# A change to a kernel

A Trainium2 kernel in raw Bass. Each change is traced through the code before it is run; then its result is given, and at the end why.

## The inputs

From the reference program:

~~~python
D_MODEL = 1024
BATCH = 1
SEQ = 256
DEPTH = 1
DEC_BATCH = 8
DEC_SEQ = 1
PAST_LEN = 2048
PAGE_SIZE = 128
GLA_HEADS = 4
GLA_KEY_WIDTH = D_MODEL // 2
GLA_VAL_WIDTH = D_MODEL
GLA_DK = GLA_KEY_WIDTH // GLA_HEADS
GLA_DV = GLA_VAL_WIDTH // GLA_HEADS
GLA_GATE_RANK = 16
GLA_GATE_TAU = 16.0
GLA_CHUNK = 64
RG_WIDTH = D_MODEL
RG_BLOCKS = 8
RG_BLOCK_W = RG_WIDTH // RG_BLOCKS
CONV_W = 4
RG_C = 8.0
N_BRANCH = 2
N_IN = 2 * GLA_KEY_WIDTH + 2 * GLA_VAL_WIDTH + GLA_GATE_RANK + RG_WIDTH + N_BRANCH * D_MODEL
N_EXPERTS = 32
TOP_K = 4
D_EXPERT = D_MODEL
SWIGLU_LIMIT = 7.0
SWIGLU_ALPHA = 1.702
MOE_BLOCK = 128
DEEPNORM_ALPHA = (2.0 * DEPTH) ** 0.25
DEEPNORM_BETA = (8.0 * DEPTH) ** -0.25
LN_EPS = 1e-5
kernel_name = 'gla_rglru_moe_deepnorm_step'
~~~

The reference program's inputs, by name, type and shape:

~~~text
x_prompt: float32 [1, 256, 1024]
x_sample: float32 [8, 1, 1024]
state_gla: float32 [1, 8, 4, 128, 256]
state_rglru: float32 [1, 8, 1024]
state_conv: float32 [1, 8, 3, 1024]
ln1_g: float32 [1, 1024]
ln1_b: float32 [1, 1024]
w_in: float32 [1, 1024, 6160]
gla_w_a2: float32 [1, 16, 512]
gla_b_a: float32 [1, 512]
gla_norm_g: float32 [1, 1024]
rg_conv_w: float32 [1, 4, 1024]
rg_conv_b: float32 [1, 1024]
rg_w_a: float32 [1, 8, 128, 128]
rg_b_a: float32 [1, 1024]
rg_w_x: float32 [1, 8, 128, 128]
rg_b_x: float32 [1, 1024]
rg_lambda: float32 [1, 1024]
b_merge: float32 [1, 2048]
w_branch: float32 [1, 2, 1024, 1024]
w_o: float32 [1, 1024, 1024]
ln2_g: float32 [1, 1024]
ln2_b: float32 [1, 1024]
router_w: float32 [1, 1024, 32]
router_b: float32 [1, 32]
moe_w_gu: float32 [1, 32, 1024, 2048]
moe_b_gu: float32 [1, 32, 2048]
moe_w_down: float32 [1, 32, 1024, 1024]
moe_b_down: float32 [1, 32, 1024]
~~~

## The kernel

This version passes the check below. Parts that the changes do not touch are left out, as marked.

~~~python
from contextlib import ExitStack
import concourse.bass as bass
from concourse import mybir
F32 = mybir.dt.float32
BF16 = mybir.dt.bfloat16
F32R = mybir.dt.float32r
I32 = mybir.dt.int32
ALU = mybir.AluOpType
ACT = mybir.ActivationFunctionType
AX_X = mybir.AxisListType.X
P = 128
D = 1024
NB = D // P
SEQ, DEC = 256, 8
T = SEQ + DEC
H, DK, DV = 4, 128, 256
CH = 64
NCH = SEQ // CH
RANK = 16
CW = 4
CIN = CW - 1 + SEQ + DEC * CW
COUT = CIN - (CW - 1)
E = 32
SPLITS = 3
CAP = 64
PAIRS = E // 2
PASSES = -(-T // CAP)
MIDDLE = 5
F = D
ALPHA = 2.0 ** 0.25
EPS = 1e-5
LIMIT, SWISH = 7.0, 1.702
TILES = [(0, P), (P, P), (2 * P, DEC)]
NT = len(TILES)
FAR = 4096.0
WCOL = 256
SLOT = NB * T
PACK = {}
# ... lines 39 to 44 left out
NPACK = _at
OUT_CONVP, OUT_CONVS, OUT_HP, OUT_HS = 0, 24, 24 + 192, 24 + 192 + 8
NOUT = OUT_HS + NB * DEC
# ... lines 48 to 61 left out
def build(nc, xT, w_in, w_branch, w_o, gla_w_a2, rg_w_a, rg_w_x, state_gla, pack, b_gu, ln2_g, ln2_b,
# ... lines 63 to 70 left out
    def add_tiles(name, matrix, col, blocks):
        for b in range(0, blocks, 2):
            tiles.append((name, b, matrix, col + b * P))
# ... lines 74 to 85 left out
    NSPLIT = len(split_jobs)
    NX = NSPLIT - 3 * NB
    split_of = {n: p for p, n in enumerate(split_jobs)}
    M0 = split_of["m0"]
    with ExitStack() as ctx:
        def sb(name, shape, dt=F32):
            return ctx.enter_context(nc.sbuf_tensor(name, shape, dt))
        def ps(name, shape):
            return ctx.enter_context(nc.psum_tensor(name, shape, F32))
        def sem(name):
            return ctx.enter_context(nc.semaphore(name))
# ... lines 97 to 103 left out
        WB = NB * P
# ... lines 105 to 116 left out
        def slot(i, first=0, size=SLOT):
            return arena[:, i * SLOT + first:i * SLOT + first + size]
        def blocks(ap, n):
            return ap.rearrange("p (n t) -> p n t", n=n)
        HALF = H * T
# ... lines 122 to 152 left out
        ln2 = gu_w[:, 0, :].rearrange("p (a n) -> p a n", a=2)
# ... lines 154 to 157 left out
        HF = F // 2
# ... lines 159 to 162 left out
        swT = x_flat[:, D + 768:D + 768 + T]
# ... lines 164 to 170 left out
        y2 = slot(0, 0, NT * D).rearrange("p (t n) -> p t n", t=NT)
        consts = sb("consts", [P, NPACK])
        def con(name):
            a, w = PACK[name]
            return consts[:, a:a + w]
# ... lines 176 to 178 left out
        before = sb("before", [P, P])
# ... lines 180 to 204 left out
        rs1 = sb("rs1", [P, 2, NT])
# ... lines 206 to 216 left out
        QD = D // 4
# ... lines 218 to 228 left out
        NRX = (PASSES + 1) * E
# ... lines 230 to 239 left out
        GATE, UP, DOWN, ACTT = (pool4[:, i, :] for i in range(4))
        GATH, SCAT, SCAT2 = ub, ob, ub
        GATE1, UP1 = ob[:, 0, :], ob[:, 1, :]
        MID = [ob[:, 0, :], ob[:, 1, :], ub[:, 0, :], ub[:, 1, :]]
        FIN = [[ub[:, 0, :], ub[:, 1, :]], [ob[:, 0, :], ob[:, 1, :]]]
        FIND, SUMD = DOWN[:, 0:QD], GATE[:, 0:2]
        DOWN_EVEN, DOWN_LAST = GATE, [UP[:, 0:QD], ACTT[:, 0:QD]]
# ... lines 247 to 255 left out
        warm_set, pads_set = sem("warm_set"), sem("pads_set")
        ln2_in, rb_in, bdn_in = (sem(n) for n in ("ln2_in", "rb_in", "bdn_in"))
        dst_in = [sem(f"dst_in{i}") for i in range(4)]
        dst_out = [sem(f"dst_out{i}") for i in range(4)]
        stored = sem("stored")
        stored_early = sem("stored_early")
        pool_c = sem("pool_c")
# ... lines 263 to 270 left out
        o_var, o_std, o_norm = (sem(n) for n in ("o_var", "o_std", "o_norm"))
        y_stat, y_var, y_std, y_rs, y_norm = (sem(n) for n in ("y_stat", "y_var", "y_std", "y_rs", "y_norm"))
        pick0 = sem("pick0")
        cdw_done, gath0, xg0_act, xg0_dve = (sem(n) for n in ("cdw_done", "gath0", "xg0_act", "xg0_dve"))
        mid_full, mid_read, yacc_set = sem("mid_full"), sem("mid_read"), sem("yacc_set")
        lg_done, ex_done, sel_done, flag_done = (sem(n) for n in ("lg_done", "ex_done", "sel_done", "flag_done"))
        small_done = sem("small_done")
        gu_in = [sem(f"gu_in{k}") for k in range(NB // 2)]
        dn_even_in = [sem(f"dn_even_in{q}") for q in range(NB // 4)]
        dn_odd_in = [sem(f"dn_odd_in{i}") for i in range(3)]
        dn_one_in = sem("dn_one_in")
        dn_cols_in = [[sem(f"dn_cols_in{s}{i}") for i in range(2)] for s in range(2)]
        cols_done = sem("cols_done")
        gu_used, dn_used = sem("gu_used"), sem("dn_used")
        braw_in, b3_step, oh_ready = sem("braw_in"), sem("b3_step"), sem("oh_ready")
        eo_last = [sem(f"eo_last{i}") for i in range(2)]
        dec_rows, dec_sums, dec_var, dec_std, dec_done, ln2d_in = (
            sem(n) for n in ("dec_rows", "dec_sums", "dec_var", "dec_std", "dec_done", "ln2d_in"))
        lgt_full, lgt_read = sem("lgt_full"), sem("lgt_read")
        swt_last, last_full, scat_last = (sem(n) for n in ("swt_last", "last_full", "scat_last"))
        act_tr, actt_ready = sem("act_tr"), sem("actt_ready")
        picked, wpicked = sem("picked"), sem("wpicked")
        gath_done, xg_ready = sem("gath_done"), sem("xg_ready")
        gu_read, gclip, sig_done, act_ready = (sem(n) for n in ("gu_read", "gclip", "sig_done", "act_ready"))
        eo_ready, scat_done, scat_read = (sem(n) for n in ("eo_ready", "scat_done", "scat_read"))
        y2_var, y2_std, y2_done, tail = (sem(n) for n in ("y2_var", "y2_std", "y2_done", "tail_step"))
        def bank(name):
            return pool4[:, job[name] % 4, :]
        def open_job(eng, name):
            i = job[name]
            if i >= 4:
                eng.wait_ge(drained[i % 4], i // 4)
        def wait_filled(eng, name):
            eng.wait_ge(filled[job[name] % 4], job[name] // 4 + 1)
        def wait_drained(eng, name):
            eng.wait_ge(drained[job[name] % 4], job[name] // 4 + 1)
        fl = lambda name: filled[job[name] % 4]
        dr = lambda name: drained[job[name] % 4]
        def raw_block(p):
            i, half = tile_of[split_jobs[p]]
            return ring[:, i % 4, :, half * P:(half + 1) * P]
        def wait_raw(eng, p):
            i = tile_of[split_jobs[p]][0]
            eng.wait_ge(tile_in[i % 4], 16 * (i // 4 + 1))
        class Steps:
            def __init__(self, eng, s):
                self.eng, self.s, self.n, self.base = eng, s, 0, 0
            def done(self, ins):
                ins.then_inc(self.s, 1)
                self.n += 1
            def settle(self):
                self.eng.wait_ge(self.s, self.base + self.n)
        def moe_loops(eng, body, amid=None, last=PAIRS - 1):
            with eng.Fori(1, MIDDLE if amid else PAIRS // 2) as pair:
                body(pair, pair)
            if amid:
                amid()
                with eng.Fori(MIDDLE, PAIRS // 2) as pair:
                    body(pair, pair)
            eng.wait_ge(flag_done, 1)
            over = eng.value_load(flag[0:1, 0:1], min_val=0, max_val=1)
            with eng.If(over == 1):
                with eng.Fori(0, PASSES - 1) as turn:
                    with eng.Fori(PAIRS // 2, PAIRS - 1) as pair:
                        body(turn * PAIRS + pair, pair)
                    body(turn * PAIRS + (PAIRS - 1), PAIRS - 1)
                    with eng.Fori(0, PAIRS // 2) as pair:
                        body(turn * PAIRS + PAIRS + pair, pair)
            rest = over * ((PASSES - 1) * PAIRS)
            with eng.Fori(PAIRS // 2, last) as pair:
                body(rest + pair, pair)
            return rest + last
        block = ctx.enter_context(nc.Block())
        @block.sync
        def _(sp):
            def load_gu(k, e):
                rows = w_gu[0, e, k // 2 * 2 * P:(k // 2 + 1) * 2 * P, :].rearrange("(p a) n -> p a n", a=2)
                sp.dma_start(gu_w[:, k, :], rows[:, k % 2, :]).then_inc(gu_in[k // 2], 16)
            def load_two(k, e):
                sp.dma_start(gu_w[:, 2 * k:2 * k + 2, :], w_gu[0, bass.ds(e, 1), 2 * k * P:(2 * k + 2) * P, :]
                             .rearrange("e (p a) n -> (e p) a n", a=2)).then_inc(gu_in[k], 16)
            def down_rows(e, q):
                return w_down[0, bass.ds(e, 1), 4 * q * P:(4 * q + 4) * P, :].rearrange("e (p a) n -> (e p) a n", a=4)
            def load_even(q, e):
                sp.dma_start(dn_w[:, 4 * q:4 * q + 4, :], down_rows(e, q)).then_inc(dn_even_in[q], 16)
            def load_first(i):
                own = slice(i % 2 * 2, i % 2 * 2 + 2)
                sp.dma_start(dn_w[:, 2 * i:2 * i + 2, :], down_rows(0, i // 2)[:, own, :]).then_inc(dn_even_in[i // 2], 16)
            def load_odd(i, e):
                rows = (down_rows(e, 0), down_rows(e, 1)[:, 0:2, :], down_rows(e, 1)[:, 2:4, :])[i]
                sp.dma_start(dn_odd[i], rows).then_inc(dn_odd_in[i], 16)
            def load_one(half):
                own = slice(2 * half, 2 * half + 2)
                sp.dma_start(dn_odd[0][:, own, :], down_rows(1, 0)[:, own, :]
                             ).then_inc((dn_odd_in[0], dn_one_in)[half], 16)
            def load_x(half):
                own = slice(4 * half, 4 * half + 4)
                sp.dma_start(x_raw[:, own, :], xT[:, own, :]).then_inc(x_landed[half], 16)
# ... lines 369 to 419 left out
            def next_gu(n, e):
                for k in range(NB // 2):
                    sp.wait_ge(gu_used, n * NB + 2 * k + 2 - NB)
                    load_two(k, e)
            def next_dn(n, e, odd):
                for i, used in enumerate((4, 6, 8) if odd else (4, 8)):
                    sp.wait_ge(dn_used, n * NB + used - 2 * NB)
                    (load_odd if odd else load_even)(i, e)
            def body(it, pair):
                for j in range(2):
                    e = j if pair is PAIRS - 1 else pair * 2 + 2 + j
                    next_gu(it * 2 + 2 + j, e)
                    next_dn(it * 2 + 2 + j, e, j)
# ... lines 433 to 440 left out
            next_dn(n, E - 2, 0)
            sp.wait_ge(dn_used, n * NB + 4 - NB)
            load_odd(0, E - 1)
            sp.wait_ge(dn_used, n * NB)
            for s in range(2):
                for i in range(2):
                    cols = slice(s * HF, (s + 1) * HF)
                    sp.dma_start(dn_odd[1 + i][:, :, cols], down_rows(E - 1, 1)[:, 2 * i:2 * i + 2, cols]
                                 ).then_inc(dn_cols_in[s][i], 16)
            sp.wait_ge(gu_used, (n + 1) * NB + 1)
            for i, row in enumerate((ln2_g, ln2_b)):
                sp.dma_start(ln2[:, i, :], row.partition_broadcast(P).rearrange("p a e -> p (a e)")).then_inc(ln2_in, 16)
            sp.wait_ge(y2_done, 1)
            sp.dma_start(y_prompt[0, 0:P, :], y2[:, 0, :]).then_inc(stored, 16)
            for s in range(2):
                cols = slice(s * HF, (s + 1) * HF)
                sp.wait_ge(y2_done, s + 2)
                sp.dma_start(y_prompt[0, P:SEQ, cols], y2[:, 1, cols]).then_inc(stored, 16)
            sp.wait_ge(stored, 16 * 7)
        @block.gpsimd
        def _(pool):
            g = nc.gpsimd
            g.memset(ident[:, :], 0.0).then_inc(pool_c, 1)
            g.memset(keep[:, :], 1.0).then_inc(pool_c, 1)
            g.iota(iota[:, :], pattern=[[1, CAP]], base=0, channel_multiplier=0,
                   allow_small_or_imprecise_dtypes=True).then_inc(pool_c, 1)
            pool.wait_ge(pool_c, 4)
            g.affine_select(out=ident[:, :], in_=ident[:, :], compare_op=ALU.not_equal, fill=1.0, base=0,
                            pattern=[[-1, P]], channel_multiplier=1).then_inc(pool_c, 1)
            g.affine_select(out=before[:, :], in_=ones[:, :], compare_op=ALU.is_gt, fill=0.0, base=0,
                            pattern=[[1, P]], channel_multiplier=-1).then_inc(pool_c, 1)
# ... lines 472 to 496 left out
            def state_load(b):
                i = b % 4
                pool.wait_ge(dst_out[i], 16)
                pool.dma_start(dstate[i].rearrange("p (h v) -> p h v", h=H),
                               state_gla[0, b].rearrange("h p v -> p h v")).then_inc(dst_in[i], 16)
# ... lines 502 to 519 left out
            pool.dma_start(bdn, b_down[0]).then_inc(bdn_in, 16)
            wait_drained(pool, f"wo{NB - 1}")
            pool.wait_ge(cdw_done, 3)
            g.tensor_copy(yacc, affine[:, NB:2 * NB].unsqueeze(2).to_broadcast([P, NB, T])).then_inc(yacc_set, 1)
            pool.wait_ge(stored_early, 32)
            for i in range(4):
                pool.wait_ge(dst_out[i], 32)
            for j in range(4):
                for i, row in enumerate((ln2_g, ln2_b)):
                    pool.dma_start(ln2d[32 * j:32 * j + DEC, i, :],
                                   row[:, j * QD:(j + 1) * QD].partition_broadcast(DEC).rearrange("p a e -> p (a e)")
                                   ).then_inc(ln2d_in, 16)
        @block.tensor
        def _(pe):
            mm = nc.tensor.matmul
            def project(name, stage=0):
                p = split_of[name]
                pe.wait_ge(w_hi, p + 1)
                if p:
                    pe.wait_ge(w_lo, p + 1)
                open_job(pe, name)
                h, l = wh[p % SPLITS], wl[p % SPLITS]
                if p == 0:
                    for k in range(NB):
                        pe.wait_ge(x_lo, k + 1)
                        for i in range(2):
                            mm(bank(name)[:, 0:T], h[:, k, :], operands[0][i][k], start=(k == 0 and i == 0), stop=False)
                    pe.wait_ge(w_lo, 1)
                    for k in range(NB):
                        last = mm(bank(name)[:, 0:T], l[:, k, :], xh[:, k, :], start=False, stop=(k == NB - 1))
                    last.then_inc(fl(name), 1)
                    return
                for k in range(NB):
                    if name in ("b10", "b00", "wo0"):
                        pe.wait_ge(x_lo, stage * NB + k + 1)
                    high, low = (part[k] for part in operands[stage % 2])
                    mm(bank(name)[:, 0:T], h[:, k, :], high, start=(k == 0), stop=False)
                    mm(bank(name)[:, 0:T], h[:, k, :], low, start=False, stop=False)
                    last = mm(bank(name)[:, 0:T], l[:, k, :], high, start=False, stop=(k == NB - 1))
                last.then_inc(fl(name), 1)
            def turn(name, pieces):
                open_job(pe, name)
                for out, in_ in pieces:
                    rows = in_.shape[0]
                    last = nc.tensor.transpose(out, in_, ident[0:rows, 0:rows])
                last.then_inc(fl(name), 1)
# ... lines 566 to 609 left out
            def turn_decode(name, pieces):
                open_job(pe, name)
                for j, col, in_ in pieces:
                    last = mm(bank(name)[32 * j:32 * j + DEC, col:col + P], in_, ident[:, :], start=True, stop=True)
                last.then_inc(fl(name), 1)
# ... lines 615 to 629 left out
            def place(h, p0):
                q0_ = p0 if h < 2 else CH - p0
                return ob[q0_:q0_ + CH, h // 2, (h % 2) * DV:(h % 2 + 1) * DV]
            def intra(t):
                for h in range(2):
                    for p0 in (0, CH):
                        for head in (h, h + 2):
                            rows = slice(p0, p0 + CH)
                            mm(place(head, p0), scs[rows, 2 * head + t, :], vtok[rows, t, head * DV:(head + 1) * DV],
                               start=(h == 0), stop=True, skip_group_check=True)
            def inter(c, state):
                cols = slice(c * CH, (c + 1) * CH)
                for h in range(2):
                    for head in (h, h + 2):
                        last = mm(place(head, c % 2 * CH), qe[:, head, cols], state[:, head, :], start=False, stop=True,
                                  skip_group_check=True)
                return last
            def update(t, pair):
                for h in (2 * pair, 2 * pair + 1):
                    for i in range(2):
                        rows = slice(i * CH, (i + 1) * CH)
                        last = mm(ub[:, i, (h % 2) * DV:(h % 2 + 1) * DV], kdt[rows, t, h * DK:(h + 1) * DK],
                                  vtok[rows, t, h * DV:(h + 1) * DV], start=True, stop=True)
                last.then_inc(u_full, 1)
# ... lines 654 to 713 left out
            def logits(half):
                for k in range(4 * half, 4 * half + 4):
                    wait_drained(pe, f"wo{k}")
                for j in range(4):
                    k = 4 * half + j
                    last = mm(ob[32 * j:32 * j + E, 0, 0:T], router_w[:, k, :], yT[:, k, :], start=(half == 0),
                              stop=(half == 1), skip_group_check=True)
                return last
            def turn_y(s):
                for t, (first, rows) in enumerate(TILES):
                    name = f"yt{t}{s}"
                    turn(name, [(bank(name)[0:rows, c * P:(c + 1) * P], yT[:, 4 * s + c, first:first + rows])
                                for c in range(4)])
            def keep_clock(count):
                for i in range(count):
                    mm(ub[:, 1, 0:T], ident[:, :], consts[:, 0:T], start=True, stop=True)
# ... lines 730 to 756 left out
            def gather(half, then):
                for t, (first, rows) in ((2, TILES[2]), (0, TILES[0]), (1, TILES[1])):
                    pe.wait_ge(*{2: (pick0, 1), 0: (pick0, 2), 1: (picked, 1)}[t])
                    for c in range(4):
                        n = 4 * half + c
                        last = mm(GATH[:, half, c * P:(c + 1) * P], ytok[0:rows, t, n // 2 * 2 * P + n % 2:(n // 2 + 1) * 2 * P:2],
                                  pick[0:rows, t, :],
                                  start=(t == 2 and c == 0), stop=(t == 1), skip_group_check=True)
                last.then_inc(then, 1)
            def turn_weights(done, out=SCAT[:, 0, :]):
                for t, (first, rows) in enumerate(TILES):
                    last = nc.tensor.transpose(out[:, first:first + rows], wpick[0:rows, t, :],
                                               ident[0:rows, 0:rows])
                last.then_inc(done, 1)
# ... lines 771 to 773 left out
            def final_rows(out, s, first, rows):
                for c in range(4):
                    mm(out[:, c * P:(c + 1) * P], yacc[:, 4 * s + c, first:first + rows], ident[:, :],
                       start=(c == 0), stop=False, is_transpose=True)
            def quarters(gate, up):
                return [((gate, up)[f // 2][f % 2 * CAP:(f % 2 + 1) * CAP, :], slice(f * HF, (f + 1) * HF))
                        for f in range(4)]
            def turn_act(n):
                pe.wait_ge(act_ready, n + 1)
                for c in range(4):
                    last = nc.tensor.transpose(ACTT[:, c * P:(c + 1) * P],
                                               act_s[:, c * P:(c + 1) * P], ident[:, :])
                last.then_inc(act_tr, 1)
            def down(n, it, odd, out=DOWN, act_rows=act_t, own=range(NB), first=False):
                pe.wait_ge(actt_ready, n + 1)
                if out is DOWN:
                    pe.wait_ge(eo_ready, n + 1)
                for k in own:
                    place, row = odd_blocks[k]
                    if odd:
                        pe.wait_ge(dn_odd_in[place], it * 16 + 16)
                        if first and k == 2:
                            pe.wait_ge(dn_one_in, 16)
                    else:
                        pe.wait_ge(dn_even_in[k // 4], it * 16 + 32)
                    block = dn_odd[place][:, row, :] if odd else dn_w[:, k, :]
                    for s in range(2):
                        last = mm(out[s * CAP:(s + 1) * CAP, :], act_rows[:, k % 4, k // 4 * CAP:(k // 4 + 1) * CAP],
                                  block[:, s * HF:(s + 1) * HF], start=(k == 0), stop=(k == NB - 1))
                    last.then_inc(dn_used, 1)
            def expert_bias(n):
                pe.wait_ge(gu_read, n + 1)
                pe.wait_ge(oh_ready, n + 1)
                for out, cols in quarters(GATE, UP):
                    mm(out, oh[:, :], b3[:, cols], start=True, stop=False)
# ... lines 809 to 839 left out
            def amid():
                banks = iter(range(2 * NB + 1))
                def mid_bank():
                    m = next(banks)
                    if m >= 4:
                        pe.wait_ge(mid_read, m - 3)
                    return MID[m % 4]
# ... lines 847 to 862 left out
                pe.wait_ge(mid_read, 2 * NB + 1)
            def up_products(n, j, blocks_):
                for k in blocks_:
                    pe.wait_ge(gu_in[k // 2], n * 16 + 32)
                    for out, cols in quarters(GATE, UP):
                        last = mm(out, xg[:, k, j * CAP:(j + 1) * CAP], gu_w[:, k, cols],
                                  start=False, stop=(k == NB - 1))
                    last.then_inc(gu_used, 1)
            def add_former(it):
                pe.wait_ge(eo_ready, it * 2 + 1)
                for d in range(4):
                    if d == 2:
                        expert_bias(it * 2 + 1)
                        turn_act(it * 2)
                    pe.wait_ge(scat_read, it * 5 - 3 + max(d - 1, 0))
                    for x in range(2):
                        last = mm((SCAT, SCAT2)[d % 2][:, x, 0:T], eo[:, (2 * d + x) * P:(2 * d + x + 1) * P],
                                  swT, start=True, stop=True)
                    last.then_inc(scat_done, 1)
            def body(it, pair):
                n = it * 2
                pe.wait_ge(xg_ready, it)
                expert_bias(n)
                up_products(n, 0, range(NB))
                add_former(it)
                down(n, it, 0)
                up_products(n + 1, 1, range(NB))
                pe.wait_ge(picked, it + 2)
                pe.wait_ge(scat_read, it * 5 + 1)
                gather(0, gath_done)
                turn_act(n + 1)
                gather(1, gath_done)
                pe.wait_ge(wpicked, it + 1)
                turn_weights(scat_done)
                down(n + 1, it, 1)
            def last_pair(it):
                n = it * 2
                pe.wait_ge(xg_ready, it)
                expert_bias(n)
                up_products(n, 0, range(NB))
                pe.wait_ge(scat_read, it * 5 - 3)
                for t in range(2):
                    for s in range(2):
                        final_rows(FIN[t][s], s, t * P, P)
                pe.wait_ge(eo_ready, it * 2 + 1)
                for c in range(NB):
                    row, col = c // 2 * 32, c % 2 * P
                    mm(FIND[row:row + DEC, col:col + P], yacc[:, c, SEQ:T], ident[:, :],
                       start=(c % 2 == 0), stop=False, skip_group_check=True)
                expert_bias(n + 1)
                turn_act(n)
                for t in range(2):
                    for s in range(2):
                        sum_rows(t, s, False)
                for q in range(4):
                    sum_decode(q, False)
                up_products(n + 1, 1, range(4))
                pe.wait_ge(wpicked, it + 1)
                pe.wait_ge(actt_ready, n + 1)
                turn_weights(scat_last, ACTT)
                up_products(n + 1, 1, range(4, NB))
                pe.wait_ge(gclip, n + 2)
                down(n, it, 0, out=DOWN_EVEN, own=range(4))
                pe.wait_ge(swt_last, 1)
                turn_act(n + 1)
                down(n, it, 0, out=DOWN_EVEN, own=range(4, NB))
                pe.wait_ge(gu_read, n + 3)
                pe.wait_ge(actt_ready, n + 2)
                pe.wait_ge(dn_odd_in[0], it * 16 + 16)
                for k in range(4):
                    for s in range(2):
                        last_cols(k, s)
                for i in range(2):
                    pe.wait_ge(dn_cols_in[0][i], 16)
                    for k in (4 + 2 * i, 5 + 2 * i):
                        last = last_cols(k, 0)
                last.then_inc(cols_done, 1)
                pe.wait_ge(dn_cols_in[1][0], 16)
                for k in (4, 5):
                    last_cols(k, 1)
                pe.wait_ge(eo_ready, n + 2)
                pe.wait_ge(eo_last[0], 2)
                for t in range(2):
                    sum_rows(t, 0, True).then_inc(last_full, 1)
                pe.wait_ge(dn_cols_in[1][1], 16)
                for k in (6, 7):
                    last = last_cols(k, 1)
                last.then_inc(cols_done, 1)
                for q in range(2):
                    sum_decode(q, True)
                pe.wait_ge(eo_last[1], 2)
                for t in range(2):
                    sum_rows(t, 1, True).then_inc(last_full, 1)
                for q in range(2, 4):
                    last = sum_decode(q, True)
                last.then_inc(last_full, 1)
            def sum_rows(t, s, stop):
                return mm(FIN[t][s], swT[:, t * P:(t + 1) * P], eo[:, s * HF:(s + 1) * HF], start=False, stop=stop)
            def sum_decode(q, stop):
                return mm(FIND[32 * q:32 * q + DEC, :], swT[:, SEQ:T], eo[:, q * QD:(q + 1) * QD],
                          start=False, stop=stop, skip_group_check=True)
            def last_cols(k, s):
                place, row = odd_blocks[k]
                for x in range(2):
                    first = s * HF + x * QD
                    last = mm(DOWN_LAST[s][x * CAP:(x + 1) * CAP, :], act_last[:, k % 4, k // 4 * CAP:(k // 4 + 1) * CAP],
                              dn_odd[place][:, row, first:first + QD], start=(k == 0), stop=(k == NB - 1))
                return last
# ... lines 971 to 975 left out
        def _(sc):
            me = Steps(sc, act)
            a = nc.scalar.activation
            def high_part(p):
                if p >= NSPLIT:
                    return
                if p >= SPLITS:
                    wait_filled(sc, split_jobs[p - SPLITS])
                wait_raw(sc, p)
                nc.scalar.copy(wh[p % SPLITS][:, :, :], raw_block(p)).then_inc(w_hi, 1)
            def after(name):
                high_part(split_of[name] + SPLITS)
            def high_operand(k, src, stage):
                nc.scalar.copy(operands[stage % 2][0][k], src[:, k, :]).then_inc(x_hi, 1)
            def evict(name, dst, then, scale=None):
                wait_filled(sc, name)
                if scale is None:
                    nc.scalar.copy(dst, bank(name)[:, 0:T]).then_inc(dr(name), 1)
                else:
                    nc.scalar.mul(dst, bank(name)[:, 0:T], scale).then_inc(dr(name), 1)
                high_part(then)
# ... lines 997 to 1041 left out
            def rg_exps(blocks_):
                for n in blocks_:
                    a(decay[:, n, :], rgate[:, n, :], ACT.Exp, scale=sp_[:, 3, n:n + 1]).then_inc(rg_exp, 1)
            def rg_tanhs(blocks_):
                for n in blocks_:
                    a(rgate[:, n, :], rgate[:, n, :], ACT.Tanh, scale=sp_[:, 4, n:n + 1]).then_inc(rg_exp, 1)
# ... lines 1048 to 1076 left out
            def merge_gate(n):
                wait_filled(sc, f"m{n}")
                dst = mgla[:, n, :] if n < NB else mrg[:, n - NB, :]
                a(dst, bank(f"m{n}")[:, 0:T], ACT.Sigmoid, bias=con("b_merge")[:, n:n + 1]).then_inc(dr(f"m{n}"), 1)
                after(f"m{n}")
# ... lines 1082 to 1138 left out
            sc.wait_ge(y_var, 1)
            a(rs1[:, 0, :], rs1[:, 0, :], ACT.Sqrt).then_inc(y_std, 1)
            sc.wait_ge(y_rs, 1)
            for n in range(NB):
                wait_drained(sc, f"yt{n % NT}1")
            for t, (first, rows) in enumerate(TILES):
                a(ytok[0:rows, t, :], ytok[0:rows, t, :], ACT.Identity, bias=nmr[0:rows, t:t + 1],
                  scale=rs1[0:rows, 1, t:t + 1]).then_inc(y_norm, 1)
            def take(n, view):
                return a(xg[:, n, :], view, ACT.Identity, bias=con("ln1_b2")[:, n:n + 1], scale=con("ln1_g2")[:, n:n + 1])
# ... lines 1149 to 1154 left out
            def sigmoid(n):
                sc.wait_ge(gclip, n + 1)
                a(sbuf_, gbuf, ACT.Sigmoid, scale=SWISH).then_inc(sig_done, 1)
            def turned_act(n, act_rows=act_t):
                sc.wait_ge(act_tr, n + 1)
                nc.scalar.copy(act_rows, ACTT.rearrange("p (c s) -> p c s", c=4)).then_inc(actt_ready, 1)
            def gathered(it):
                for b in range(NB):
                    if b % 4 == 0:
                        sc.wait_ge(gath_done, it * 2 + 1 + b // 4)
                    last = take(b, GATH[:, b // 4, b % 4 * P:(b % 4 + 1) * P])
                last.then_inc(xg_ready, 1)
            def output_rows(n, j):
                sc.wait_ge(dn_used, n * NB + NB)
                for s in range(2):
                    last = nc.scalar.copy(eo[j * CAP:(j + 1) * CAP, s * HF:(s + 1) * HF], DOWN[s * CAP:(s + 1) * CAP, :])
                last.then_inc(eo_ready, 1)
            def body(it, pair):
                for j in range(2):
                    n = it * 2 + j
                    sigmoid(n)
                    turned_act(n)
                    if j == 1:
                        gathered(it)
                    sc.wait_ge(scat_done, it * 5)
                    output_rows(n, j)
# ... lines 1181 to 1190 left out
            turned_act(n)
            sigmoid(n + 1)
            turned_act(n + 1, act_last)
            sc.wait_ge(dn_used, n * NB + NB)
            for s in range(2):
                last = nc.scalar.copy(eo[0:CAP, s * HF:(s + 1) * HF], DOWN_EVEN[s * CAP:(s + 1) * CAP, :])
            last.then_inc(eo_ready, 1)
            for s in range(2):
                sc.wait_ge(cols_done, s + 1)
                nc.scalar.copy(eo[CAP:2 * CAP, s * HF:s * HF + QD], DOWN_LAST[s][0:CAP, :]).then_inc(eo_last[s], 1)
            sc.wait_ge(y2_var, 1)
            a(rs1[:, 0, 0:2], rs1[:, 0, 0:2], ACT.Sqrt).then_inc(y2_std, 1)
            sc.wait_ge(dec_var, 1)
            a(rsd[:, 1:2], rsd[:, 1:2], ACT.Sqrt).then_inc(dec_std, 1)
            sc.wait_ge(dec_done, 1)
            for j in range(4):
                sc.dma_start(y_sample.rearrange("b s d -> (b s) d")[:, j * QD:(j + 1) * QD], yd[32 * j:32 * j + DEC, :]
                             ).then_inc(stored, 16)
        @block.vector
        def _(v):
            me = Steps(v, dve)
            V = nc.vector
            stt, tt, ts = V.scalar_tensor_tensor, V.tensor_tensor, V.tensor_scalar
            def low_operand(k, src, stage):
                v.wait_ge(x_hi, stage * NB + k + 1)
                high, low = operands[stage % 2]
                tt(low[k], src[:, k, :], high[k], ALU.subtract).then_inc(x_lo, 1)
            def late_part(p):
                if p >= NSPLIT:
                    return
                v.wait_ge(w_hi, p + 1)
                tt(wl[p % SPLITS][:, :, :], raw_block(p), wh[p % SPLITS][:, :, :], ALU.subtract).then_inc(w_lo, 1)
# ... lines 1223 to 1320 left out
            me.settle()
            stt(root, root, 1.0, rgate, ALU.add, ALU.mult).then_inc(rg_root, 1)
            late_part(25)
            late_part(26)
            h0 = blocks(con("h0"), NB)
            me.done(V.memset(mx[:, :, :], 0.0))
            def g_gate(n):
                v.wait_ge(gsig, n + 1)
                stt(gT[:, n, :], bank(f"g{n}")[:, 0:T], con("norm_g")[:, n:n + 1], gT[:, n, :], ALU.mult, ALU.mult
                    ).then_inc(dr(f"g{n}"), 1)
            def scan(n):
                return V.tensor_tensor_scan(hs[:, n, 0:SEQ], decay[:, n, 0:SEQ], igate[:, n, 0:SEQ], 0.0,
                                            ALU.mult, ALU.add)
# ... lines 1334 to 1380 left out
            def k_row(b):
                ts(km[:, b % 2, :], kdec, dmask[:, b:b + 1], None, ALU.mult).then_inc(km_done, 1)
# ... lines 1383 to 1386 left out
            for t in range(2):
                for pair in range(2):
                    at = 8 * t + 4 * pair
                    v.wait_ge(u_full, 2 * t + pair + 1)
                    for h in (2 * pair, 2 * pair + 1):
                        u = ub[:, 0, (h % 2) * DV:(h % 2 + 1) * DV]
                        if t:
                            stt(Se[:, h, :], Sg[:, h, :], ebl[:, h, 2:3], u, ALU.mult, ALU.add).then_inc(s_done, 1)
                        else:
                            V.tensor_copy(Se[:, h, :], u).then_inc(s_done, 1)
# ... lines 1397 to 1399 left out
                    for h in (2 * pair, 2 * pair + 1):
                        u = ub[:, 1, (h % 2) * DV:(h % 2 + 1) * DV]
                        c = 2 * t + 1
                        stt(Sg[:, h, :], Se[:, h, :], ebl[:, h, c:c + 1], u, ALU.mult, ALU.add).then_inc(s_done, 1)
                    for m in ((0,), (1, 2), (3,), (4, 5, 6, 7))[2 * t + pair]:
                        late_part(M0 + SPLITS + m)
                        if t and pair:
                            low_operand(m - 4, hs, 1)
            def norm_stats(tiles_):
                me.settle()
                for t in tiles_:
                    rows = TILES[t][1]
                    for h in range(H):
                        me.done(V.bn_aggr(mv[0:rows, t, h, :], st[0:rows, t, h, :]))
                me.settle()
                a, b, rows = tiles_[0], tiles_[-1] + 1, TILES[tiles_[0]][1]
                ts(rs[0:rows, 0, a * H:b * H].rearrange("p (t h) -> p t h", h=H), mv[0:rows, a:b, :, 1], EPS, None, ALU.add
                   ).then_inc(o_var, 1)
# ... lines 1418 to 1447 left out
            def normalise(t, h):
                o = otok[:, t, h * DV:(h + 1) * DV]
                return ts(o, o, mv[:, t, h, 0:1], rs[:, 1, t * H + h:t * H + h + 1], ALU.subtract, ALU.mult)
            def norm_stats_decode():
                me.done(V.bn_stats(st[:, 2, 0, :], odec))
                me.settle()
                me.done(V.bn_aggr(mv[:, 2, 0, :], st[:, 2, 0, :]))
                me.settle()
                ts(rs[:, 0, 2 * H:2 * H + 1], mv[:, 2, 0, 1:2], EPS, None, ALU.add).then_inc(o_var, 1)
# ... lines 1457 to 1499 left out
            for n in range(NB):
                wait_filled(v, f"wo{n}")
                stt(yT[:, n, :], x_res[:, n, :], ALPHA, bank(f"wo{n}")[:, 0:T], ALU.mult, ALU.add).then_inc(dr(f"wo{n}"), 1)
                late_part(split_of[f"wo{n}"] + SPLITS)
                if n == 0:
# ... lines 1505 to 1523 left out
            me.settle()
            ts(rs1[:, 0, :], mv1[:, :, 1], EPS, None, ALU.add).then_inc(y_var, 1)
            v.wait_ge(y_std, 1)
            me.done(V.reciprocal(rs1[:, 1, :], rs1[:, 0, :]))
            me.settle()
            stt(nmr[:, :], mv1[:, :, 0], -1.0, rs1[:, 1, :], ALU.mult, ALU.mult).then_inc(y_rs, 1)
            wait_filled(v, "lg")
            for t, (first, rows) in enumerate(TILES):
# ... lines 1532 to 1564 left out
            def choose(first):
                tt(pick.rearrange("p t (j c) -> p t j c", j=2), iota4,
                   rankx[:, :, first].unsqueeze(3).to_broadcast([P, NT, 2, CAP]), ALU.is_equal).then_inc(picked, 1)
            for i, t in enumerate((2, 0, 1)):
                tt(pick[:, t, :].rearrange("p (j c) -> p j c", j=2), iota[:, :].unsqueeze(1).to_broadcast([P, 2, CAP]),
                   rankx[:, t, 0:2].unsqueeze(2).to_broadcast([P, 2, CAP]), ALU.is_equal
                   ).then_inc(picked if i == 2 else pick0, 1)
            V.reduce_max(red[:, 0, 0:1], bank("rk")[:, NT * E:(NT + 1) * E], AX_X).then_inc(dr("rk"), 1)
            V.memset(rs[0:1, 1, 0:1], 0.0).then_inc(gu_read, 1)
            V.memset(rs[0:1, 1, 1:2], 0.0).then_inc(scat_read, 1)
            v.wait_ge(pool_c, 15)
            def one_hot(first):
                ts(oh[:, :], which[:, :], eid[:, first], None, ALU.is_equal).then_inc(oh_ready, 1)
# ... lines 1578 to 1591 left out
            me.settle()
            me.done(V.reciprocal(red[:, 3, :], red[:, 1, :]))
            me.settle()
            me.done(tt(wtx[:, :, 0:E], ex[:, :, :], red[:, 3, :].unsqueeze(2).to_broadcast([P, NT, E]), ALU.mult))
# ... lines 1596 to 1599 left out
            def turned_weights(it):
                v.wait_ge(scat_done, it * 5 + 1)
                V.tensor_copy(swT, SCAT[:, 0, 0:T]).then_inc(scat_read, 1)
            def add_scattered(it):
                v.wait_ge(scat_read, it * 5 - 3)
                for d in range(4):
                    v.wait_ge(scat_done, it * 5 - 3 + d)
                    y = yacc[:, 2 * d:2 * d + 2, :]
                    tt(y, y, (SCAT, SCAT2)[d % 2][:, :, 0:T], ALU.add).then_inc(scat_read, 1)
            def weights_of(own):
                tt(wpick.rearrange("p t (j c) -> p t j c", j=2), pick.rearrange("p t (j c) -> p t j c", j=2),
                   wtx[:, :, own].unsqueeze(3).to_broadcast([P, NT, 2, CAP]), ALU.mult).then_inc(wpicked, 1)
            def clip(n, gate, up):
                v.wait_ge(gu_used, n * NB + NB)
                ts(gbuf, gate, LIMIT, None, ALU.min).then_inc(gclip, 1)
                ts(ubuf, up, LIMIT, -LIMIT, ALU.min, ALU.max).then_inc(gu_read, 1)
            def activate(n):
                v.wait_ge(gclip, n + 1)
                v.wait_ge(gu_read, n + 2)
                me.done(stt(tbuf, ubuf, 1.0, gbuf, ALU.add, ALU.mult))
                me.settle()
                v.wait_ge(sig_done, n + 1)
                tt(act_s.rearrange("s (a p) -> s a p", a=4), tbuf.rearrange("s (p a) -> s a p", a=4),
                   sbuf_.rearrange("s (p a) -> s a p", a=4), ALU.mult).then_inc(act_ready, 1)
            def amid():
                m = iter(range(2 * NB + 1))
                def mid_bank():
                    i = next(m)
                    v.wait_ge(mid_full, i + 1)
                    return MID[i % 4]
                V.tensor_copy(wT, mid_bank()[0:E, 0:T]).then_inc(mid_read, 1)
                for n in range(NB):
                    stt(yacc[:, n, :], mid_bank()[:, 0:T], affine[:, n:n + 1], yacc[:, n, :], ALU.mult, ALU.add
                        ).then_inc(mid_read, 1)
                v.wait_ge(mid_read, NB + 1)
# ... lines 1635 to 1637 left out
            def body(it, pair, final=False):
                me.n, me.base = 0, it * STEP + base
                for j in range(2):
                    n = it * 2 + j
                    e = pair * 2 + j
                    clip(n, GATE, UP)
                    if not (final and j == 1):
                        one_hot(slice(e + 1, e + 2) if final else bass.ds(e + 1, 1))
                    activate(n)
                    if j == 1 and not final:
                        turned_weights(it)
                    if j == 0:
                        if not final:
                            add_scattered(it)
                        weights_of(slice(E - 2, E) if final else bass.ds(pair * 2, 2))
                        if final:
                            v.wait_ge(scat_last, 1)
                            V.tensor_copy(swT, ACTT[:, 0:T]).then_inc(swt_last, 1)
                        else:
                            v.wait_ge(wpicked, it + 1)
                            v.wait_ge(gath_done, it * 2)
                            choose(bass.ds(it * 2 + 2, 2))
                assert me.n == STEP, me.n
            STEP = 2
            base = me.n
            me.n, me.base = 0, base
            clip(0, GATE, UP)
            one_hot(slice(1, 2))
            activate(0)
            weights_of(slice(0, 2))
            v.wait_ge(wpicked, 1)
            choose(slice(2, 4))
            clip(1, GATE1, UP1)
            one_hot(slice(2, 3))
            activate(1)
            turned_weights(0)
            assert me.n == STEP, me.n
            v.wait_ge(yacc_set, 1)
            at = moe_loops(v, body, amid)
            body(at, PAIRS - 1, final=True)
            me.s, me.n, me.base = tail, 0, 0
            def last_rows(s):
                v.wait_ge(cols_done, s + 1)
                V.tensor_copy(eo[CAP:2 * CAP, s * HF + QD:(s + 1) * HF], DOWN_LAST[s][CAP:2 * CAP, :]).then_inc(eo_last[s], 1)
            def stats(t, s):
                v.wait_ge(last_full, 2 * s + t + 1)
                me.done(V.bn_stats(st1[:, t, s, :], FIN[t][s]))
            def centre(t):
                for s in range(2):
                    cols = slice(s * HF, (s + 1) * HF)
                    me.done(stt(y2[:, t, cols], FIN[t][s], mv1[:, t, 0:1], ln2[:, 0, cols], ALU.subtract, ALU.mult))
            last_rows(0)
            stats(0, 0)
# ... lines 1691 to 1696 left out
                me.done(V.bn_aggr(mv1[:, t, :], st1[:, t, :, :].rearrange("p a b -> p (a b)")))
            me.settle()
            ts(rs1[:, 0, 0:2], mv1[:, 0:2, 1], EPS, None, ALU.add).then_inc(y2_var, 1)
            v.wait_ge(last_full, 5)
            me.done(V.bn_stats(std[:, :], FIND))
            me.settle()
            me.done(V.bn_aggr(mvd[:, :], std[:, :]))
            me.settle()
            stt(mvd[:, 1:2], mvd[:, 0:1], mvd[:, 0:1], mvd[:, 1:2], ALU.mult, ALU.add).then_inc(dec_rows, 1)
            v.wait_ge(ln2_in, 32)
            centre(0)
            v.wait_ge(y2_std, 1)
            me.done(V.reciprocal(rs1[:, 1, 0:2], rs1[:, 0, 0:2]))
            v.wait_ge(dec_sums, 1)
            me.done(V.tensor_copy(rsd[:, 0:1], SUMD[:, 0:1]))
            me.settle()
            me.done(stt(rsd[:, 1:2], rsd[:, 0:1], rsd[:, 0:1], SUMD[:, 1:2], ALU.mult, ALU.subtract))
            stt(y2[:, 0, :], y2[:, 0, :], rs1[:, 1, 0:1], ln2[:, 1, :], ALU.mult, ALU.add).then_inc(y2_done, 1)
            me.settle()
            ts(rsd[:, 1:2], rsd[:, 1:2], -1.0, EPS, ALU.mult, ALU.add).then_inc(dec_var, 1)
            v.wait_ge(ln2d_in, 16 * 8)
            me.done(stt(yd, FIND, rsd[:, 0:1], ln2d[:, 0, :], ALU.subtract, ALU.mult))
            centre(1)
            v.wait_ge(dec_std, 1)
            me.done(V.reciprocal(rsd[:, 2:3], rsd[:, 1:2]))
            me.settle()
            stt(yd, yd, rsd[:, 2:3], ln2d[:, 1, :], ALU.mult, ALU.add).then_inc(dec_done, 1)
            for s in range(2):
                cols = slice(s * HF, (s + 1) * HF)
                stt(y2[:, 1, cols], y2[:, 1, cols], rs1[:, 1, 1:2], ln2[:, 1, cols], ALU.mult, ALU.add).then_inc(y2_done, 1)
_NAMES = ("xT", "w_in", "w_branch", "w_o", "gla_w_a2", "rg_w_a", "rg_w_x", "state_gla", "pack", "moe_b_gu",
          "ln2_g", "ln2_b", "router_b", "moe_w_gu", "moe_w_down", "moe_b_down")
_OUTS = (("y_prompt", (1, SEQ, D)), ("y_sample", (DEC, 1, D)), ("gla_prompt", (1, 1, H, DK, DV)),
         ("gla_sample", (1, DEC, H, DK, DV)), ("small", (P, NOUT)))
def kernel(**inputs):
    import numpy as np
    import concourse.bacc as bacc
    from concourse.bass_utils import run_bass_kernel_spmd as run
    x = {k: np.asarray(v) for k, v in inputs.items()}
    def channels(a):
        a = np.moveaxis(a, -1, 0)
        a = a.reshape((-1, P) + a.shape[1:])
        return np.moveaxis(a, 1, 0)
    def in_twos(a):
        return np.ascontiguousarray(np.moveaxis(a.reshape(NB // 2, P, 2), 1, 0)).reshape(P, NB)
# ... lines 1742 to 1753 left out
    x["xT"] = channels(tokens)
    nc = bacc.Bacc("TRN2", target_bir_lowering=False, num_devices=1)
    arrays, args = {}, []
    for name in _NAMES:
        a = np.ascontiguousarray(x[name])
        arrays[f"in_{name}"] = a
        args.append(nc.dram_tensor(f"in_{name}", a.shape, mybir.dt.from_np(a.dtype), kind="ExternalInput").ap())
    for name, shape in _OUTS:
        args.append(nc.dram_tensor(f"out_{name}", shape, F32, kind="ExternalOutput").ap())
# ... lines 1763 to 1765 left out
    def rows(a, inner):
        a = a.reshape((P, NB) + inner)
        return np.moveaxis(a, (1, 0), (-2, -1)).reshape(inner + (D,))
# ... lines 1769 to 1775 left out
~~~

## The check

Each version is built for the chip and then run in the instruction-level simulator with its race detector on. The run must end, and the outputs must be finite and agree with the reference within bounds. A version can fail by a data race, a semaphore race, a deadlock, NaN or inf, wrong values, a read of memory that it has not written, or a refusal by the build. The simulator fills memory that was never written with NaN and refuses most reads of bytes that still belong to an earlier tile.

## Change 1, to the kernel above

~~~diff
--- before.py
+++ after.py
@@ -280,7 +280,8 @@
         dn_odd_in = [sem(f"dn_odd_in{i}") for i in range(3)]
         dn_one_in = sem("dn_one_in")
         dn_cols_in = [[sem(f"dn_cols_in{s}{i}") for i in range(2)] for s in range(2)]
-        cols_done = sem("cols_done")
+        cols_done, y2_rs, y2_last = sem("cols_done"), sem("y2_rs"), sem("y2_last")
+        y2_scaled = sem("y2_scaled")
         gu_used, dn_used = sem("gu_used"), sem("dn_used")
         braw_in, b3_step, oh_ready = sem("braw_in"), sem("b3_step"), sem("oh_ready")
         eo_last = [sem(f"eo_last{i}") for i in range(2)]
@@ -450,13 +451,12 @@
             sp.wait_ge(gu_used, (n + 1) * NB + 1)
             for i, row in enumerate((ln2_g, ln2_b)):
                 sp.dma_start(ln2[:, i, :], row.partition_broadcast(P).rearrange("p a e -> p (a e)")).then_inc(ln2_in, 16)
-            sp.wait_ge(y2_done, 1)
-            sp.dma_start(y_prompt[0, 0:P, :], y2[:, 0, :]).then_inc(stored, 16)
-            for s in range(2):
-                cols = slice(s * HF, (s + 1) * HF)
-                sp.wait_ge(y2_done, s + 2)
-                sp.dma_start(y_prompt[0, P:SEQ, cols], y2[:, 1, cols]).then_inc(stored, 16)
-            sp.wait_ge(stored, 16 * 7)
+            for t, done in ((0, y2_done), (1, y2_last)):
+                for s in range(2):
+                    cols = slice(s * HF, (s + 1) * HF)
+                    sp.wait_ge(done, s + 1)
+                    sp.dma_start(y_prompt[0, t * P:(t + 1) * P, cols], y2[:, t, cols]).then_inc(stored, 16)
+            sp.wait_ge(stored, 16 * 8)
         @block.gpsimd
         def _(pool):
             g = nc.gpsimd
@@ -529,6 +529,11 @@
                     pool.dma_start(ln2d[32 * j:32 * j + DEC, i, :],
                                    row[:, j * QD:(j + 1) * QD].partition_broadcast(DEC).rearrange("p a e -> p (a e)")
                                    ).then_inc(ln2d_in, 16)
+            pool.wait_ge(ln2_in, 32)
+            for s in range(2):
+                cols = slice(s * HF, (s + 1) * HF)
+                pool.wait_ge(y2_scaled, s + 1)
+                g.tensor_tensor(y2[:, 0, cols], y2[:, 0, cols], ln2[:, 1, cols], ALU.add).then_inc(y2_done, 1)
         @block.tensor
         def _(pe):
             mm = nc.tensor.matmul
@@ -911,16 +916,16 @@
                        start=(c % 2 == 0), stop=False, skip_group_check=True)
                 expert_bias(n + 1)
                 turn_act(n)
-                for t in range(2):
-                    for s in range(2):
-                        sum_rows(t, s, False)
                 for q in range(4):
                     sum_decode(q, False)
-                up_products(n + 1, 1, range(4))
+                for s in range(2):
+                    sum_rows(0, s, False)
+                up_products(n + 1, 1, range(NB))
+                for s in range(2):
+                    sum_rows(1, s, False)
                 pe.wait_ge(wpicked, it + 1)
                 pe.wait_ge(actt_ready, n + 1)
                 turn_weights(scat_last, ACTT)
-                up_products(n + 1, 1, range(4, NB))
                 pe.wait_ge(gclip, n + 2)
                 down(n, it, 0, out=DOWN_EVEN, own=range(4))
                 pe.wait_ge(swt_last, 1)
@@ -948,12 +953,10 @@
                 for k in (6, 7):
                     last = last_cols(k, 1)
                 last.then_inc(cols_done, 1)
-                for q in range(2):
-                    sum_decode(q, True)
                 pe.wait_ge(eo_last[1], 2)
                 for t in range(2):
                     sum_rows(t, 1, True).then_inc(last_full, 1)
-                for q in range(2, 4):
+                for q in range(4):
                     last = sum_decode(q, True)
                 last.then_inc(last_full, 1)
             def sum_rows(t, s, stop):
@@ -1200,6 +1203,10 @@
                 nc.scalar.copy(eo[CAP:2 * CAP, s * HF:s * HF + QD], DOWN_LAST[s][0:CAP, :]).then_inc(eo_last[s], 1)
             sc.wait_ge(y2_var, 1)
             a(rs1[:, 0, 0:2], rs1[:, 0, 0:2], ACT.Sqrt).then_inc(y2_std, 1)
+            sc.wait_ge(y2_rs, 1)
+            for s in range(2):
+                cols = slice(s * HF, (s + 1) * HF)
+                nc.scalar.mul(y2[:, 0, cols], y2[:, 0, cols], rs1[:, 1, 0:1]).then_inc(y2_scaled, 1)
             sc.wait_ge(dec_var, 1)
             a(rsd[:, 1:2], rsd[:, 1:2], ACT.Sqrt).then_inc(dec_std, 1)
             sc.wait_ge(dec_done, 1)
@@ -1650,10 +1657,7 @@
                         if not final:
                             add_scattered(it)
                         weights_of(slice(E - 2, E) if final else bass.ds(pair * 2, 2))
-                        if final:
-                            v.wait_ge(scat_last, 1)
-                            V.tensor_copy(swT, ACTT[:, 0:T]).then_inc(swt_last, 1)
-                        else:
+                        if not final:
                             v.wait_ge(wpicked, it + 1)
                             v.wait_ge(gath_done, it * 2)
                             choose(bass.ds(it * 2 + 2, 2))
@@ -1675,6 +1679,8 @@
             v.wait_ge(yacc_set, 1)
             at = moe_loops(v, body, amid)
             body(at, PAIRS - 1, final=True)
+            v.wait_ge(scat_last, 1)
+            V.tensor_copy(swT, ACTT[:, 0:T]).then_inc(swt_last, 1)
             me.s, me.n, me.base = tail, 0, 0
             def last_rows(s):
                 v.wait_ge(cols_done, s + 1)
@@ -1706,12 +1712,12 @@
             v.wait_ge(ln2_in, 32)
             centre(0)
             v.wait_ge(y2_std, 1)
-            me.done(V.reciprocal(rs1[:, 1, 0:2], rs1[:, 0, 0:2]))
+            me.settle()
+            V.reciprocal(rs1[:, 1, 0:2], rs1[:, 0, 0:2]).then_inc(y2_rs, 1)
             v.wait_ge(dec_sums, 1)
             me.done(V.tensor_copy(rsd[:, 0:1], SUMD[:, 0:1]))
             me.settle()
             me.done(stt(rsd[:, 1:2], rsd[:, 0:1], rsd[:, 0:1], SUMD[:, 1:2], ALU.mult, ALU.subtract))
-            stt(y2[:, 0, :], y2[:, 0, :], rs1[:, 1, 0:1], ln2[:, 1, :], ALU.mult, ALU.add).then_inc(y2_done, 1)
             me.settle()
             ts(rsd[:, 1:2], rsd[:, 1:2], -1.0, EPS, ALU.mult, ALU.add).then_inc(dec_var, 1)
             v.wait_ge(ln2d_in, 16 * 8)
@@ -1723,7 +1729,9 @@
             stt(yd, yd, rsd[:, 2:3], ln2d[:, 1, :], ALU.mult, ALU.add).then_inc(dec_done, 1)
             for s in range(2):
                 cols = slice(s * HF, (s + 1) * HF)
-                stt(y2[:, 1, cols], y2[:, 1, cols], rs1[:, 1, 1:2], ln2[:, 1, cols], ALU.mult, ALU.add).then_inc(y2_done, 1)
+                if s == 0:
+                    v.wait_ge(y2_rs, 1)
+                stt(y2[:, 1, cols], y2[:, 1, cols], rs1[:, 1, 1:2], ln2[:, 1, cols], ALU.mult, ALU.add).then_inc(y2_last, 1)
 _NAMES = ("xT", "w_in", "w_branch", "w_o", "gla_w_a2", "rg_w_a", "rg_w_x", "state_gla", "pack", "moe_b_gu",
           "ln2_g", "ln2_b", "router_b", "moe_w_gu", "moe_w_down", "moe_b_down")
 _OUTS = (("y_prompt", (1, SEQ, D)), ("y_sample", (DEC, 1, D)), ("gla_prompt", (1, 1, H, DK, DV)),
~~~

### Trace

1. The diff, hunk by hunk.
- Semaphores: `y2_rs`, `y2_last` and `y2_scaled` are new.
- Sync: `y_prompt` is stored in four half tiles, halves of tile 0 on `y2_done` and halves of tile 1 on `y2_last`. The last wait is 16*8.
- Gpsimd: it waits `ln2_in` 32, then per half waits `y2_scaled` and adds `ln2[:, 1, cols]` into `y2[:, 0, cols]`, incrementing `y2_done`.
- Tensor, before the last down: `sum_decode(q, False)` moves first, `sum_rows(0, ..)` follows, all eight `up_products(n + 1, ..)` come together, then `sum_rows(1, ..)`, then `turn_weights`. Banks: FIND (DOWN), FIN (ub, ob), GATE, UP, ACTT.
- Tensor tail: all four `sum_decode(q, True)` stand after the last `sum_rows`.
- Scalar: two `mul` of `y2[:, 0, cols]` by `rs1[:, 1, 0:1]` after `y2_rs`.
- Vector: the `swT` copy from ACTT moves behind the final body; a settle precedes the reciprocal, which increments `y2_rs`; the tile 0 `stt` goes; the tile 1 `stt` waits `y2_rs` and increments `y2_last`.

2. Can the moved `swT` copy close a cycle? With n = 2*it, Vector in the final body runs clip(n), one_hot, activate(n), weights_of, clip(n+1), activate(n+1), then waits `scat_last`. clip(n+1) waits `gu_used` (n+1)*8+8. Tensor gives that after eight `up_products`, whose order no longer has `wpicked`, `actt_ready` or `turn_weights` in front. Before them stand `expert_bias(n + 1)` (`gu_read` n+2, from clip(n); `oh_ready` n+2, from the final body's first one_hot) and `turn_act(n)` (`act_ready` n+1). All are earlier in Vector's order.
activate(n+1) waits `sig_done` n+2. Scalar reaches `sigmoid(n + 1)` after `turned_act(n)`, which needs `act_tr` n+1 from `turn_act(n)`, already issued, and `gclip` n+2 from clip(n+1). Then Vector waits `scat_last`; Tensor gives it after `wpicked` it+1 and `actt_ready` n+1, neither dependent on the copy. Tensor waits `swt_last` only before `turn_act(n + 1)`. No cycle.

3. Is ACTT overwritten too early? `turn_weights(scat_last, ACTT)` stays behind `pe.wait_ge(actt_ready, n + 1)`, so Scalar has read the transposed activations. The next writer of ACTT is `turn_act(n + 1)`, behind `swt_last`. Between them `down(.., own=range(4))` writes GATE, a different bank, after `gclip` n+2. Vector reads ACTT while Tensor writes GATE: distinct banks, so no collision by the Trainium skill's PSUM page.

4. Does the copy overwrite `swT` under a reader? The old-weight readers are the `sum_decode(.., False)` and all `sum_rows(.., False)`; every one is issued before `turn_weights`. Matmuls complete in program order, as the Trainium skill's TensorE page says, so `scat_last` covers them. The new-weight readers follow `swt_last`. The first old-weight reader follows `scat_read` it*5-3: for it = 1 that is 2, the start memset plus turned_weights(0), and each body adds 5, so the previous pair's weights are in place.

5. `eo` for the delayed `sum_rows(1, s, False)`: the next writer of `eo[0:CAP]` is Scalar after `dn_used` n*8+8, which comes from `down(n)` behind these products in Tensor's order. The other half is written after `cols_done`, later still. Closed.

6. Accumulation: FIND's quadrant 0 gets start at c = 0, not at c = 1 (other columns), quadrant 1 at c = 2, and so on; `sum_decode` then adds. Nothing else writes DOWN in between, because `down(n)` goes to GATE and the last expert to UP and ACTT. FIN[1] is ob 0 and 1; no `up_products` or bias writes ob. Moving the False sums across GATE/UP work changes no bits in their banks.

7. Tail order: `last_full` is still 1, 2 for the s = 0 tiles, 3, 4 for s = 1, and 5 on the last `sum_decode`. `stats(t, s)` waits 2*s+t+1, matching; FIND is read after 5. `sum_decode(0..1, True)` read `eo` columns 0:512, behind `eo_last[0]` 2 earlier and now `eo_last[1]` too. Vector reading FIN banks while Tensor writes DOWN is a different bank. The left-out Vector lines between `stats(0, 0)` and the aggregation cannot be checked here, but the counts they can use are unchanged.

8. Scalar's new reads of `y2[:, 0, ..]`: the writers are both `centre(0)` instructions, counted on `tail`. The new `me.settle()` waits for them before the reciprocal, and `y2_rs` fires on that reciprocal. So Scalar after `y2_rs` sees centre(0) and `rs1[:, 1, 0:2]`. The reciprocal reads `rs1[:, 0, 0:2]` after `y2_std`. It is no longer counted by `me`; its other reader is ordered: the tile 1 `stt` has `if s == 0: v.wait_ge(y2_rs, 1)`, and the s = 1 trip follows it.

9. Removed `stt` on tile 0: did a wait go with it? None did. The following settle still covers the SUMD `stt` before `ts(rsd[:, 1:2], ..)`. centre(1) is counted and settled after `reciprocal(rsd[:, 2:3])`, before the tile 1 `stt`.

10. Scalar order against Vector: `y2_std`, then `y2_rs` (needs centre(0), `ln2_in`, `y2_std`), two muls, then `dec_var`. Vector waits for `dec_sums` from Tensor, then gives `dec_var`; it waits `dec_std` after that. `dec_sums` hangs on `dec_rows`, given before `y2_std`. The producing Tensor lines are left out, untouched. No cycle.

11. Gpsimd: `y2_scaled` 1 comes after Scalar's half 0, so the add reads scaled data while Scalar works on half 1, disjoint columns. `ln2_in` 32 is the full count of exactly two DMAs, so both rows have landed. Operands are fp32 SBUF, legal for that engine; no PSUM. The second add does not read what the first wrote, so the Q7 cores' lack of a barrier does no harm. Its waits before (`stored_early`, `dst_out`) are on stores issued earlier. The value is (x-mean)*g*rs + b, the same formula.

12. Does the `ln2` load still land on dead `gu_w[:, 0, :]`? It waits `gu_used` (n+1)*8+1 as the left-out n gives it, and the k = 0 increment of the last expert still marks its last reader.

13. Stores: Sync issues 4, Scalar 4 for `y_sample`; 8*16 = 128 equals `16 * 8`, where the old sum was 3+4 = 7. Each half store waits its own counter: `y2_done` 1, 2 from Gpsimd only, `y2_last` 1, 2 from Vector only. Tile 0 and 1 halves cover rows 0:256 and all 1024 columns.

14. Build: `nc.scalar.mul` with a per-partition operand is an ACTIVATE scale by a `[128,1]` pointer, which the Trainium skill's ScalarE page allows. Three semaphores are added; the total cannot be formed with names left out. No memory is added.

15. Weighing: no fault follows from the printed lines. The riskiest new access is Scalar's in-place scaling of `y2[:, 0, cols]` written by Vector; Scalar's wait for `y2_rs`, which the reciprocal behind `centre(0)` increments, closes it. The next is the late `swT` copy, closed by `swt_last` before `turn_act(n + 1)`. The residual risk is the semaphore count and left-out lines. The forecast is a pass.

Verdict before the run: it passes the check (chance of passing: 88 in 100).

### Result

The version passed the check. It also gave the right result on a Trainium2 chip.

## Why change 1 passed

A near version was refused by the build:

~~~text
ValueError: I-961: Engine Pool is invalid for TensorScalarPtr instruction. Must be DVE. A scalar_tensor_tensor runs only on the Vector engine (DVE), and the compiler refuses the program. Use nc.vector.scalar_tensor_tensor
  line 1767, in kernel: build(nc, *args)
  line 459, in build: @block.gpsimd
  line 535, in _: g.scalar_tensor_tensor(y2[:, 0, cols], y2[:, 0, cols], rs1[:, 1, 0:1], ln2[:, 1, cols], ALU.mult, ALU.add
~~~

From that version to this one:

~~~diff
--- before.py
+++ after.py
@@ -282,4 +282,5 @@
         dn_cols_in = [[sem(f"dn_cols_in{s}{i}") for i in range(2)] for s in range(2)]
         cols_done, y2_rs, y2_last = sem("cols_done"), sem("y2_rs"), sem("y2_last")
+        y2_scaled = sem("y2_scaled")
         gu_used, dn_used = sem("gu_used"), sem("dn_used")
         braw_in, b3_step, oh_ready = sem("braw_in"), sem("b3_step"), sem("oh_ready")
@@ -530,9 +531,8 @@
                                    ).then_inc(ln2d_in, 16)
             pool.wait_ge(ln2_in, 32)
-            pool.wait_ge(y2_rs, 1)
             for s in range(2):
                 cols = slice(s * HF, (s + 1) * HF)
-                g.scalar_tensor_tensor(y2[:, 0, cols], y2[:, 0, cols], rs1[:, 1, 0:1], ln2[:, 1, cols], ALU.mult, ALU.add
-                                       ).then_inc(y2_done, 1)
+                pool.wait_ge(y2_scaled, s + 1)
+                g.tensor_tensor(y2[:, 0, cols], y2[:, 0, cols], ln2[:, 1, cols], ALU.add).then_inc(y2_done, 1)
         @block.tensor
         def _(pe):
@@ -1204,4 +1204,8 @@
             sc.wait_ge(y2_var, 1)
             a(rs1[:, 0, 0:2], rs1[:, 0, 0:2], ACT.Sqrt).then_inc(y2_std, 1)
+            sc.wait_ge(y2_rs, 1)
+            for s in range(2):
+                cols = slice(s * HF, (s + 1) * HF)
+                nc.scalar.mul(y2[:, 0, cols], y2[:, 0, cols], rs1[:, 1, 0:1]).then_inc(y2_scaled, 1)
             sc.wait_ge(dec_var, 1)
             a(rsd[:, 1:2], rsd[:, 1:2], ACT.Sqrt).then_inc(dec_std, 1)
~~~

The easiest place to break was the moved work on tile 0. The removed Vector `stt` did two operations at once: multiply by `rs1[:, 1, 0:1]` and add `ln2[:, 1, :]`. The near version issued that fused form as `g.scalar_tensor_tensor(...)`, and the build refused it: "Engine Pool is invalid for TensorScalarPtr instruction. Must be DVE." The rule that decides the case comes from that message: `scalar_tensor_tensor` runs only on the Vector engine.

This version splits the work. Scalar runs `nc.scalar.mul(y2[:, 0, cols], y2[:, 0, cols], rs1[:, 1, 0:1])`, a per-partition scale, which the Trainium skill's ScalarE page allows. Gpsimd runs only `g.tensor_tensor(..., ALU.add)` on SBUF operands, an operation that the skill's GPSIMD page describes there.

The split adds an intermediate value in `y2`. `pool.wait_ge(y2_scaled, s + 1)` orders each add behind its scaling. In front of both, Scalar waits for `y2_rs`, which the reciprocal behind `centre(0)` increments, so Scalar sees `centre(0)` finished. The late `swT` copy is safe because it waits `scat_last`, which Tensor gives after the last reader of the old weights, and because `turn_act(n + 1)` and the readers of the new weights stay behind `pe.wait_ge(swt_last, 1)`. What happens without these waits was not run.

The trace in hindsight. The forecast was right. Step 11 decided the place that the near version's message marks: it closed the Pool add by operand legality, the `y2_scaled` order and the full `ln2_in` count. Step 14 closed the scaling on Scalar, and step 8 the order from `centre(0)` through `y2_rs`. Recounted: eight stores give 128, `scat_read` is 2 for it = 1, and `last_full` ends at 5. Steps 7, 10, 12 and 14 rested partly on left-out lines: the statistics, the `dec_sums` producer, Sync's n and the semaphore total. The passing check settles the build doubt about the semaphores and shows no deadlock.

To carry over. When elementwise work moves from the Vector engine to Gpsimd, check that the exact instruction form exists there: `scalar_tensor_tensor` is refused, while a plain `tensor_tensor` add builds. If the work is split in two, check that each half's second step is ordered behind the first step's completion, as it is here by waiting on the first step's own increment.
